# Swapping two quarters of the split activations so that every direct pair product streams a contiguous moving operand

A Trainium2 kernel in raw Bass, reviewed for correctness before it was run.

## The reference

~~~python
import jax, jax.numpy as jnp
from jax import lax
import numpy as np
D_MODEL = 2048
BATCH = 1
SEQ = 512
DEPTH = 1
MEM_LEN = 256
EPS = 1e-6
HG_HEADS = 6
HG_DK = 128
HG_DV = 128
HG_WIDTH = HG_HEADS * HG_DK
HG_CHUNK = 64
DIL_GROUPS = ((128, 1), (512, 4), (2048, 16))
DIL_HEADS_PER_GROUP = 4
DIL_HEADS = DIL_HEADS_PER_GROUP * len(DIL_GROUPS)
DIL_HEAD_DIM = 64
DIL_WIDTH = DIL_HEADS * DIL_HEAD_DIM
DIL_QBLOCK = 128
ALIBI_MAX = 8.0
MEM_HEADS = 4
MEM_HEAD_DIM = 128
MEM_WIDTH = MEM_HEADS * MEM_HEAD_DIM
N_BRANCH = 3
MIX_WIDTH = HG_WIDTH + DIL_WIDTH + MEM_WIDTH
N_IN = 5 * HG_WIDTH + 3 * DIL_WIDTH + MEM_WIDTH + N_BRANCH * D_MODEL
PEER_HEADS = 8
PEER_NKEYS = 128
PEER_N_EXPERTS = PEER_NKEYS * PEER_NKEYS
PEER_HALF = 128
PEER_QDIM = 2 * PEER_HALF
PEER_TOPK = 16
PEER_TBLOCK = 64
kernel_name = "hybrid_hgrn2_dilated_mem_peer_encoder"
def rmsnorm(x, g):
    xf = x.astype(jnp.float32)
    y = xf * lax.rsqrt(jnp.mean(xf * xf, axis=-1, keepdims=True) + EPS)
    return (y * g.astype(jnp.float32)).astype(x.dtype)
def hgrn2_scan(q, k, v, logf):
    B, H, S, dk = q.shape
    dv = v.shape[-1]
    n = S // HG_CHUNK
    def chunks(t):
        return jnp.moveaxis(t.reshape(B, H, n, HG_CHUNK, t.shape[-1]), 2, 0)
    mask = jnp.tril(jnp.ones((HG_CHUNK, HG_CHUNK), dtype=bool))[:, :, None]
    def step(state, inp):
        qc, kc, vc, lf = inp
        b = jnp.cumsum(lf, axis=2)
        o_inter = jnp.einsum('bhtc,bhcv->bhtv', qc * jnp.exp(b), state)
        diff = b[:, :, :, None, :] - b[:, :, None, :, :]
        decay = jnp.exp(jnp.where(mask, diff, -jnp.inf))
        a = jnp.einsum('bhtsc,bhsc->bhts', qc[:, :, :, None, :] * decay, kc)
        o_intra = jnp.einsum('bhts,bhsv->bhtv', a, vc)
        b_last = b[:, :, -1:, :]
        new_state = jnp.exp(b_last[:, :, 0, :])[..., None] * state + jnp.einsum(
            'bhsc,bhsv->bhcv', kc * jnp.exp(b_last - b), vc)
        return new_state, o_inter + o_intra
    init = jnp.zeros((B, H, dk, dv), jnp.float32)
    _, ys = lax.scan(step, init, (chunks(q), chunks(k), chunks(v), chunks(logf)))
    return jnp.moveaxis(ys, 0, 2).reshape(B, H, S, dv)
def dilated_group_attn(q, k, v, slopes, dilation, n_side):
    B, Hg, S, hd = q.shape
    offs = jnp.arange(-n_side, n_side + 1) * dilation
    bias = -slopes[:, None] * jnp.abs(offs).astype(jnp.float32)[None, :]
    scale = hd ** -0.5
    def block(i):
        start = i * DIL_QBLOCK
        qb = lax.dynamic_slice_in_dim(q, start, DIL_QBLOCK, axis=2)
        pos = start + jnp.arange(DIL_QBLOCK)
        idx = pos[:, None] + offs[None, :]
        valid = (idx >= 0) & (idx < S)
        idxc = jnp.clip(idx, 0, S - 1)
        kb = k[:, :, idxc]
        vb = v[:, :, idxc]
        s = jnp.einsum('bhqd,bhqkd->bhqk', qb, kb).astype(jnp.float32) * scale + bias[None, :, None, :]
        s = jnp.where(valid[None, None], s, -1e30)
        lse = jax.nn.logsumexp(s, axis=-1)
        p = jnp.exp(s - lse[..., None]).astype(v.dtype)
        o = jnp.einsum('bhqk,bhqkd->bhqd', p, vb)
        return o, lse
    o, lse = lax.map(block, jnp.arange(S // DIL_QBLOCK))
    o = jnp.moveaxis(o, 0, 2).reshape(B, Hg, S, hd)
    lse = jnp.moveaxis(lse, 0, 2).reshape(B, Hg, S)
    return o, lse
def token_mixer(h, mem_n, w_in, b_gate, lb_f, lb_b, g_hg, w_mem_kv, w_up, w_out):
    B, S, D = h.shape
    f32 = jnp.float32
    sizes = [HG_WIDTH] * 5 + [DIL_WIDTH] * 3 + [MEM_WIDTH] + [D_MODEL] * N_BRANCH
    cuts = np.cumsum(sizes)[:-1].tolist()
    proj = h @ w_in
    (hq, hi, hff, hfb, hgate, dq, dk, dv, mq, gate_cols) = (
        *jnp.split(proj, cuts[:9], axis=-1)[:9], proj[..., cuts[8]:])
    def heads(t, nh, d):
        return t.reshape(B, S, nh, d).transpose(0, 2, 1, 3)
    def forget(z, lb):
        f = lb + (1.0 - lb) * jax.nn.sigmoid(z.astype(f32))
        return heads(1.0 - f, HG_HEADS, HG_DK), heads(jnp.log(f), HG_HEADS, HG_DK)
    q_hg = heads(hq.astype(f32), HG_HEADS, HG_DK)
    v_hg = heads(hi.astype(f32), HG_HEADS, HG_DV)
    k_f, logf_f = forget(hff, lb_f)
    k_b, logf_b = forget(hfb, lb_b)
    o_fwd = hgrn2_scan(q_hg, k_f, v_hg, logf_f)
    flip = lambda t: jnp.flip(t, axis=2)
    o_bwd = flip(hgrn2_scan(flip(q_hg), flip(k_b), flip(v_hg), flip(logf_b)))
    o_hg = o_fwd + o_bwd
    o_hg = o_hg * lax.rsqrt(jnp.mean(o_hg * o_hg, axis=-1, keepdims=True) + EPS) * g_hg.astype(f32)
    o_hg = o_hg.transpose(0, 2, 1, 3).reshape(B, S, HG_WIDTH)
    o_hg = (o_hg * jax.nn.silu(hgate.astype(f32))).astype(h.dtype)
    dq = heads(dq, DIL_HEADS, DIL_HEAD_DIM)
    dk = heads(dk, DIL_HEADS, DIL_HEAD_DIM)
    dv = heads(dv, DIL_HEADS, DIL_HEAD_DIM)
    slopes = jnp.exp2(-ALIBI_MAX * jnp.arange(1, DIL_HEADS + 1, dtype=f32) / DIL_HEADS)
    outs, lses = [], []
    for gi, (window, dil) in enumerate(DIL_GROUPS):
        sl = slice(gi * DIL_HEADS_PER_GROUP, (gi + 1) * DIL_HEADS_PER_GROUP)
        n_side = (window // 2) // dil
        o_g, lse_g = dilated_group_attn(dq[:, sl], dk[:, sl], dv[:, sl], slopes[sl], dil, n_side)
        outs.append(o_g)
        lses.append(lse_g)
    alpha = jax.nn.softmax(jnp.stack(lses, axis=0), axis=0)
    o_dil = jnp.concatenate(
        [alpha[gi][..., None].astype(h.dtype) * outs[gi] for gi in range(len(DIL_GROUPS))], axis=1)
    o_dil = o_dil.transpose(0, 2, 1, 3).reshape(B, S, DIL_WIDTH)
    q_m = heads(mq, MEM_HEADS, MEM_HEAD_DIM)
    kv = mem_n @ w_mem_kv
    M = kv.shape[1]
    k_m = kv[..., :MEM_WIDTH].reshape(B, M, MEM_HEADS, MEM_HEAD_DIM).transpose(0, 2, 1, 3)
    v_m = kv[..., MEM_WIDTH:].reshape(B, M, MEM_HEADS, MEM_HEAD_DIM).transpose(0, 2, 1, 3)
    s_m = jnp.einsum('bhqd,bhkd->bhqk', q_m, k_m).astype(f32) * (MEM_HEAD_DIM ** -0.5)
    p_m = jax.nn.softmax(s_m, axis=-1).astype(v_m.dtype)
    o_mem = jnp.einsum('bhqk,bhkd->bhqd', p_m, v_m).transpose(0, 2, 1, 3).reshape(B, S, MEM_WIDTH)
    gates = jax.nn.sigmoid((gate_cols + b_gate).astype(f32)).reshape(B, S, N_BRANCH, D).astype(h.dtype)
    w_up_hg, w_up_dil, w_up_mem = jnp.split(w_up, [HG_WIDTH, HG_WIDTH + DIL_WIDTH], axis=0)
    merged = (gates[:, :, 0] * (o_hg @ w_up_hg)
              + gates[:, :, 1] * (o_dil @ w_up_dil)
              + gates[:, :, 2] * (o_mem @ w_up_mem))
    return merged @ w_out
def peer_ffn(h, w_q, sub_keys, expert_u, expert_v):
    B, S, D = h.shape
    T = B * S
    xt = h.reshape(T, D)
    q = (xt @ w_q).reshape(T, PEER_HEADS, 2, PEER_HALF)
    s = jnp.einsum('thpc,pnc->thpn', q, sub_keys).astype(jnp.float32)
    top_s, top_i = lax.top_k(s, PEER_TOPK)
    cand_s = top_s[:, :, 0, :, None] + top_s[:, :, 1, None, :]
    cand_i = top_i[:, :, 0, :, None] * PEER_NKEYS + top_i[:, :, 1, None, :]
    kk = PEER_TOPK * PEER_TOPK
    best_s, best_pos = lax.top_k(cand_s.reshape(T, PEER_HEADS, kk), PEER_TOPK)
    expert_idx = jnp.take_along_axis(cand_i.reshape(T, PEER_HEADS, kk), best_pos, axis=-1)
    gate = jax.nn.softmax(best_s, axis=-1).astype(h.dtype)
    nb = T // PEER_TBLOCK
    n_sel = PEER_HEADS * PEER_TOPK
    xb = xt.reshape(nb, PEER_TBLOCK, D)
    ib = expert_idx.reshape(nb, PEER_TBLOCK, n_sel)
    gb = gate.reshape(nb, PEER_TBLOCK, n_sel)
    def block(args):
        xs, idx, g = args
        u_sel = expert_u[idx]
        a = jnp.einsum('tkd,td->tk', u_sel, xs)
        hid = jax.nn.gelu(a, approximate=False) * g
        return jnp.einsum('tk,tkd->td', hid, expert_v[idx])
    out = lax.map(block, (xb, ib, gb))
    return out.reshape(B, S, D)
def setup_inputs(seed: int = 0) -> dict:
    key = jax.random.key(seed)
    ks = jax.random.split(key, 20)
    f32 = jnp.float32
    def nrm(k, shape, scale):
        return jax.random.normal(k, shape, f32) * scale
    D = D_MODEL
    return {
        "x": nrm(ks[0], (BATCH, SEQ, D), 1.0),
        "mem": nrm(ks[1], (BATCH, MEM_LEN, D), 1.0),
        "g_mix": 1.0 + nrm(ks[2], (DEPTH, D), 0.02),
        "w_in": nrm(ks[3], (DEPTH, D, N_IN), D ** -0.5),
        "b_gate": nrm(ks[4], (DEPTH, N_BRANCH * D), 0.02),
        "lb_fwd_logits": nrm(ks[5], (DEPTH + 1, HG_WIDTH), 0.1),
        "lb_bwd_logits": nrm(ks[6], (DEPTH + 1, HG_WIDTH), 0.1),
        "g_hgrn": 1.0 + nrm(ks[7], (DEPTH, HG_DV), 0.02),
        "w_mem_kv": nrm(ks[8], (DEPTH, D, 2 * MEM_WIDTH), D ** -0.5),
        "g_mem": 1.0 + nrm(ks[9], (DEPTH, D), 0.02),
        "w_up": nrm(ks[10], (DEPTH, MIX_WIDTH, D), MIX_WIDTH ** -0.5),
        "w_out": nrm(ks[11], (DEPTH, D, D), D ** -0.5),
        "g_ffn": 1.0 + nrm(ks[12], (DEPTH, D), 0.02),
        "w_peer_q": nrm(ks[13], (DEPTH, D, PEER_HEADS * PEER_QDIM), D ** -0.5),
        "peer_sub_keys": nrm(ks[14], (DEPTH, 2, PEER_NKEYS, PEER_HALF), PEER_HALF ** -0.5),
        "peer_u": nrm(ks[15], (DEPTH, PEER_N_EXPERTS, D), D ** -0.5),
        "peer_v": nrm(ks[16], (DEPTH, PEER_N_EXPERTS, D), 0.5),
        "g_final": 1.0 + nrm(ks[17], (D,), 0.02),
    }
def reference(x, mem, g_mix, w_in, b_gate, lb_fwd_logits, lb_bwd_logits, g_hgrn, w_mem_kv, g_mem,
              w_up, w_out, g_ffn, w_peer_q, peer_sub_keys, peer_u, peer_v, g_final):
    lb_f_all = jnp.cumsum(jax.nn.softmax(lb_fwd_logits.astype(jnp.float32), axis=0), axis=0)
    lb_b_all = jnp.cumsum(jax.nn.softmax(lb_bwd_logits.astype(jnp.float32), axis=0), axis=0)
    for l in range(DEPTH):
        h = rmsnorm(x, g_mix[l])
        mem_n = rmsnorm(mem, g_mem[l])
        x = x + token_mixer(h, mem_n, w_in[l], b_gate[l], lb_f_all[l], lb_b_all[l], g_hgrn[l],
                            w_mem_kv[l], w_up[l], w_out[l])
        x = x + peer_ffn(rmsnorm(x, g_ffn[l]), w_peer_q[l], peer_sub_keys[l], peer_u[l], peer_v[l])
    return rmsnorm(x, g_final)
_drawn_inputs = setup_inputs
def setup_inputs(seed=0):
    import zlib
    import numpy as np
    out = dict(_drawn_inputs(seed))
    spreads = {}
    factors = {'b_gate': 5.08, 'g_hgrn': 14.327, 'g_mem': 7.655, 'g_final': 7.988, 'g_ffn': 3.147}
    for name, (base, spread) in spreads.items():
        noise = np.random.default_rng([zlib.crc32(name.encode()), seed]).standard_normal(out[name].shape)
        drawn = base * np.exp(spread * noise) if base else spread * noise
        out[name] = __import__('jax').numpy.asarray(drawn.astype(out[name].dtype))
    for name, factor in factors.items():
        out[name] = (out[name] * factor).astype(out[name].dtype)
    return out
~~~

## The kernel before

This version passed the check below.

Parts that the change does not touch are left out, as marked.

~~~python
from contextlib import ExitStack
import concourse.bass as bass
from concourse import mybir
ALU = mybir.AluOpType
ACT = mybir.ActivationFunctionType
F32 = mybir.dt.float32
F32R = mybir.dt.float32r
U32 = mybir.dt.uint32
I32 = mybir.dt.int32
AX_X = mybir.AxisListType.X
P = 128
D = 2048
KT = D // P
T = 512
TT = T // P
MEM = 256
MT = MEM // P
EPS = 1e-6
HG = 6
DIL_G = 3
DIL_S = 2
MH = 4
PH = 8
TOPK = 16
NK = 128
LEVELS = [64, 32, 16, 8, 4, 2, 1]
HT = 8
HW = HT * P
DMW = T + 3 * P
NEG = -3.0e38
N_KV = 2 * MH
N_MQ = MH
N_DIL = 3 * DIL_G
N_MEM_GATES = 4
N_DIL_GATES = 4
N_D = N_DIL + N_DIL_GATES
N_HGC = 5
N_HG_GATES = 6
N_H = N_HGC + N_HG_GATES
N_GATE = 3 * KT
C_MQ = N_KV
C_MG = C_MQ + N_MQ
C_D = C_MG + N_MEM_GATES
C_H = C_D + DIL_S * N_D
C_UP = C_H + HG * N_H
C_OUT = C_UP + KT
C_PQ = C_OUT + KT
C_U = C_PQ + 2 * PH
C_V = C_U + NK
HALVES = 2 * (C_V + NK)
U_1, U_2 = 10, 4
TD = T - P
EXTRA = 32
TV = TD - EXTRA
E_GROUPS = P // EXTRA
E_SLOTS = P // E_GROUPS
E_BLOCK = E_SLOTS // 2
TURNS = EXTRA * KT // P
TURN_K = KT // TURNS
DVE_LOWS = 3
TG = TD // P
NE = NK * NK
HID_BLOCK = 16
ROW_BUFS = 3
ROW_LAG = 4
N_INDEX = 16
PAIRS_FROM = U_1 + U_2 + 2
PAIRS = (NK - PAIRS_FROM) // 2
SEVEN = ["11", "s1", "s2", "12", "s3", "s4", "22"]
PAIR_BANKS = [(2, 0, 1, 3), (6, 4, 5, 7)]
TH = T // 2
assert PAIRS % 4 == 0 and 2 * PAIRS_FROM % 4 == 0
assert N_MEM_GATES + DIL_S * N_DIL_GATES + HG * N_HG_GATES == N_GATE
DILATIONS = (1, 4, 16)
REACH = 64
C_ID, C_ONE, C_DM = 0, P, 2 * P
C_SCAN = C_DM + 3 * DMW
C_IOTA = C_SCAN + TT * (P + 1)
C_IO16 = C_IOTA + P
C_SL = C_IO16 + TOPK
NCONST = C_SL + 12
P_MIX, P_MEM, P_FFN, P_FIN = 0, KT, 2 * KT, 3 * KT
P_BG = 4 * KT
P_LBF = P_BG + N_GATE
P_LBB = P_LBF + 2 * HG
P_HG = P_LBB + 2 * HG
NPRM = P_HG + 1
# ... lines 88 to 127 left out
PREPARED_AT = [0, 2, 3, 5, 6, 8, 9, 11]
PREPARED_FIRST = [1, 3, 4, 6, 7, 9, 10, 12]
FIRST_PRODUCT_BANK = [0, 1, 2, 3, 1, 2, 3, 1]
FIRST_DVE_LOWS = [5, 7, 9, 11]
VALUE_BANK = [0, 1, 2] * 5 + [1]
# ... lines 133 to 152 left out
GATHERS = gathers_at()
def rows_added_at(q):
    return [e for what, e in GATHERS.get(q - ROW_LAG, []) if what == "row"]
T_READY = [8, 10, 12]
SCATTERS = [(tt, TOPK * h + k) for h in range(PH) for tt in range(TG) for k in range(TOPK)]
def key_tiles(g, tt):
    return (0, TT) if g == 0 else (tt, tt + 1)
TRIPLES = [(tt, a) for tt in range(TT) for a in range(2)]
# ... lines 161 to 194 left out
def topk_names():
    dve = ["cp"]
    for w, s in ((0, "ma"), (1, "ia"), (None, "mr"), (2, "mb"), (3, "ib")):
        dve += [f"wait{w}"] * (w is not None) + [f"{s}{x}{p}" for x in range(TT) for p in range(2)]
    dve += ["if", "cand"]
    for w, s in ((4, "Ma"), (5, "Ia"), (None, "Mr"), (6, "Mb"), (7, "Ib")):
        dve += [f"wait{w}"] * (w is not None) + [f"{s}{x}" for x in range(TT)]
    return dve + ["sub", "hi", "lo", "hif", "lof", "eq0", "pr0", "out0", "eq1", "pr1", "out1"]
def encoder_block_kernel(nc, x_t, mem_t, const, level_mask, params, sub_keys_t,
                         w_kv, w_in, w_up, w_out, w_pq, w_u, w_v, out_t):
    ctx = ExitStack()
    with ctx:
        def sb(name, shape, dt=F32):
            return ctx.enter_context(nc.sbuf_tensor(name, shape, dt))
        def sem(name):
            return ctx.enter_context(nc.semaphore(name))
        def dram(name, shape):
            return nc.dram_tensor(name, shape, F32, kind="Internal").ap()
# ... lines 213 to 221 left out
        wlo = [sb(f"w_lo{s}", [P, HT, P], F32R) for s in range(4)]
        x_split = sb("x_split", [P, 2, KT, T], F32R)
        xhi, xlo = x_split[:, 0], x_split[:, 1]
        early_a = sb("early_mix_or_gates", [P, 2, T])
        early_b = sb("early_mix_or_one_hots", [P, 6, T])
# ... lines 227 to 233 left out
        WA = 15400
# ... lines 235 to 242 left out
        psum = ctx.enter_context(nc.psum_tensor("banks", [P, 8, T], F32))
# ... lines 244 to 281 left out
        gates_added = [sem(f"gates_added{t}") for t in range(TG)]
        gelu_out = [sem(f"gelu_out{b}") for b in range(2)]
        residual_in = [sem(f"residual_in{k}") for k in range(KT // 2)]
        gates_read = [sem(f"gate_matrix_in{b}") for b in range(2)]
        gelu_in = [sem(f"gelu_in{b}") for b in range(4)]
        hid_product = sem("hid_product")
        hid_hi = sem("hid_hi")
        hid_lo = sem("hid_lo")
        y_added = sem("y_added")
        result_out = sem("result_out")
        v_moved = [sem(f"v_moved{b}") for b in range(4)]
        sparse_index = sem("sparse_index")
        act_in = [sem(f"act_in{b}") for b in range(P // HID_BLOCK)]
        rows_in = [sem(f"rows_in{b}") for b in range(ROW_BUFS)]
        rows_added = sem("rows_added")
        extra_out = sem("extra_tokens_out")
        extra_in = sem("extra_tokens_in")
        extra_act_in = [sem(f"extra_act_in{b}") for b in range(2)]
        value_low = sem("value_low_by_dve")
        extra_hid = sem("extra_hid")
        extra_saved = sem("extra_sums_saved")
        extra_turned = sem("extra_sums_turned")
        sparse_saved = sem("sparse_saved")
        sparse_turned = sem("sparse_turned")
        t_step = sem("quarter_sum_step")
        t_hi = sem("quarter_sum_hi")
        t_lo = sem("quarter_sum_lo")
        pair_sum = sem("pair_weight_sum")
        pair_hi = sem("pair_hi")
        pair_lo = sem("pair_lo")
        pair_done = sem("pair_product_done")
        pair_copied = sem("pair_sum_copied_to_next_bank")
        pair_out = sem("pair_result_step")
        pair_gelu = sem("pair_gelu")
        squared = [sem(f"squared{r}") for r in range(4)]
        summed = [sem(f"squares_summed{r}") for r in range(4)]
        norm_constants = sem("norm_constants")
        means = sem("means_of_squares")
        norm = [tuple(Steps(sem(f"norm_{e}{r}"), n) for e, n in zip(("act", "dve"), norm_names(r)))
                for r in range(4)]
        odd_low = {r: Steps(sem(f"norm_pool{r}"), [f"lo{k}" for k in range(1, KT, 2)]) for r in (0, 2)}
        mp, md, ma = (Steps(sem(f"mem_{e}"), n) for e, n in zip(("pe", "dve", "act"), mem_names()))
        dp, dd, da = (Steps(sem(f"dil_{e}"), n, b) for e, n, b in zip(("pe", "dve", "act"), dil_names(), (0, 1, 0)))
        hp, hd, ha = (Steps(sem(f"hg_{e}"), n, b) for e, n, b in zip(("pe", "dve", "act"), hg_names(), (0, 1, 0)))
        UP = ["bg", "m1", "m2", "m3", "a1", "a2"]
        up = Steps(sem("merge_dve"), UP, 2 * len(UP))
        tk = Steps(sem("topk_dve"), topk_names(), 1)
        def by_class(v):
            return v.rearrange("p (u s r) -> p r s u", r=4, s=4)
        def in_order(v):
            return v.rearrange("p (r s u) -> p r s u", r=4, s=4)
        def dil_scores(g):
            return bank[2] if g == 0 else bank[3][:, P * (g - 1):P * g]
        def dil_turned(g):
            return bank[4] if g == 0 else bank[7][:, P * (g - 1):P * g]
# ... lines 337 to 372 left out
        nrm = a(T)
        mhi = xlo[:, :, 0:MEM]
        mlo = xlo[:, :, MEM:2 * MEM]
        a = Area()
        qm = a(MH, T)
# ... lines 378 to 509 left out
        def _(sp):
# ... lines 511 to 539 left out
            def load_pair(i):
# ... lines 541 to 543 left out
                if isinstance(i, int) and i == 0:
                    for s, name in enumerate(("11", "12", "21", "22")):
                        sp.wait_ge(w_lo_made, 2 * (C_U + PAIRS_FROM) + s - 3)
                        load(name, s)
                else:
# ... lines 549 to 687 left out
        def _(act):
            A = nc.scalar
            def round_half(q, s, first=False):
                act.wait_ge(w_loaded[s], 16 * q + 16)
                if not first:
                    act.wait_ge(half_done, 4 * q + (s - 3))
                A.activation(whi[s][:], raw[s][:], ACT.Copy).then_inc(w_hi_made, 1)
            def ahead(n, i, per, part):
                m = 2 * n + 4 + part
# ... lines 697 to 747 left out
            for c in range(N_KV):
# ... lines 749 to 751 left out
                chunk_ready(c, 0, 2)
                A.activation(kvm[:, c], acc[c % 2][:, 0:MEM], ACT.Copy).then_inc(acc_free, 1)
                ahead(c, 0, 2, 1)
                if c < 3:
# ... lines 756 to 763 left out
            with act.Fori(0, N_MQ // 2) as i:
                for u in range(2):
                    ahead(C_MQ + u, i, 2, 0)
                    chunk_ready(C_MQ + u, i, 2)
                    A.activation(qm[:, 2 * i + u], acc[u][:], ACT.Copy).then_inc(acc_free, 1)
                    ahead(C_MQ + u, i, 2, 1)
            def gate_chunk_out(n, i, per, b, waited):
                act.wait_ge(gate_out[b], waited + 16)
                A.activation(gst[:, b], acc[n % 2][:], ACT.Copy).then_inc(acc_free, 1)
            def gate_store(n, i, per, b, tile):
                act.wait_ge(acc_free, i * per + (n + 3))
# ... lines 775 to 843 left out
            def hg_head(p, v, last=False):
# ... lines 845 to 847 left out
                for c in range(N_HGC - 1):
# ... lines 849 to 852 left out
                    if c == 0:
                        hd.wait_iterations(act, i)
                        A.activation(hq, a_[:], ACT.Copy).then_inc(acc_free, 1)
                    elif c == 1:
                        A.activation(hv, a_[:], ACT.Copy).then_inc(acc_free, 1)
                    else:
                        A.activation(hf[:, c - 2], a_[:], ACT.Sigmoid).then_inc(acc_free, 1)
# ... lines 860 to 920 left out
            def mix_high(k):
                if k in (0, HT):
                    act.wait_ge(mix_in[k // HT], 32 if k == 0 else 16)
                if k == KT - 1:
                    hd.wait(act, "o2", HG - 1)
                A.activation(xhi[:, k], mix_tile(k), ACT.Copy).then_inc(mix_hi, 1)
            with act.Fori(0, HG // 2 - 1) as p:
                for v in range(2):
# ... lines 929 to 938 left out
            def merge_tile(u, i, last):
                if not last:
                    up.wait_iterations(act, 2 * i + u)
                    act.dma_start(gt[:, 1 - u], gate_cols[2 * i + (u + 1)]).then_inc(gate_in[1 - u], 16)
# ... lines 943 to 945 left out
                for b in range(3):
                    A.activation(gt[:, u, b], gt[:, u, b], ACT.Sigmoid, bias=bgc[:, u, b:b + 1]).then_inc(gates_made, 1)
                if not last:
                    ahead(C_UP + u, i, 2, 1)
            E2 = KT // 2 - 1
# ... lines 951 to 956 left out
            for k in range(KT):
                up.wait(act, "a2", KT - 2 if k < KT - 1 else KT - 1)
                if k == 0:
                    act.wait_ge(half_done, 2 * C_OUT)
                A.activation(xhi[:, k], merged[:, k], ACT.Copy).then_inc(merged_hi, 1)
                if k == 1:
                    ahead(C_UP + 1, E2, 2, 1)
            def out_tile(u, i, last):
                if not last:
                    act.wait_ge(out_read, 2 * i + u + 2)
                    act.dma_start(xres[:, 1 - u], x_t[:, 2 * i + (u + 1)]).then_inc(xres_in[1 - u], 16)
# ... lines 968 to 981 left out
            for k in range(KT):
                norm_hi(2, y[:, k], k, xhi[:, k])
            norm[2][1].wait(act, f"lo{KT - 2}")
            odd_low[2].wait(act, f"lo{KT - 1}")
            def save_scores(u, i):
                act.wait_ge(score_done, 2 * i + (u + 1))
                A.activation(scores[:, :, 2 * i + u], bank[2 + u][:].rearrange("p (a b) -> p a b", a=TT), ACT.Copy)\
                    .then_inc(score_saved, 1)
            def query_chunk(u, i):
                chunk_ready(C_PQ + u, i, 2)
                A.activation(qpt[:, u], acc[u][:], ACT.Copy).then_inc(acc2_free, 1)
                ahead(C_PQ + u, i, 2, 1)
            ahead(C_PQ, 0, 2, 0)
# ... lines 995 to 998 left out
            with act.Fori(1, PH) as i:
# ... lines 1000 to 1004 left out
                query_chunk(1, i)
            def expert_chunk(c, i, per, beside=None, after=None, staging=eg):
                n = C_U + c
                u = c % 2
                ahead(n, i, per, 0)
                if beside is not None:
                    beside()
                chunk_ready(n, i, per)
                if after is not None:
                    after()
                act.wait_ge(gelu_out[u], i * (8 * per) + 16 * (c // 2) + 16)
                A.activation(staging[:, u], acc[n % 2][:], ACT.Gelu).then_inc(acc2_free, 1)
                ahead(n, i, per, 1)
                act.wait_ge(acc2_free, i * per + (2 * PH + c + 3))
                act.dma_start(act_dram[i * per + c], staging[:, u]).then_inc(gelu_out[u], 16)
            def expert_chunks(first, count, staging=eg):
                with act.Fori(0, count // 2) as i:
                    for u in range(2):
                        expert_chunk(first + u, i, 2, staging=staging)
            expert_chunk(0, 0, 2, lambda: save_scores(1, PH - 1), staging=early_a)
            expert_chunk(1, 0, 2, staging=early_a)
            expert_chunks(2, U_1 - 2)
            tk.wait_iterations(act, PH)
            A.activation(sel[:, 2], sel[:, 2], ACT.Exp).then_inc(gate_exp, 1)
            expert_chunks(U_1, U_2)
            def operand_hi(i, u, name):
                n = operand_number(i, u, name)
                if name in raw_of:
                    act.wait_ge(w_loaded[raw_of[name]], 64 * i + 16 * (pair_load + u) + 16)
                else:
                    act.wait_ge(pair_sum, 16 * i + (4 * (u + 1) + int(name[1])))
                if isinstance(n, int) and n <= 4:
                    act.wait_ge(half_done, 2 * (C_U + PAIRS_FROM) + n - 4)
                else:
                    act.wait_ge(pair_done, n - 4)
                A.activation(whi[operand_slot(u, name)][:], operand_source(name), ACT.Copy).then_inc(pair_hi, 1)
            def last_chunk_ahead(c, names, beside=None):
                operand_hi(0, 0, names[0])
                if beside is not None:
                    beside()
                chunk_ready(C_U + c, 0, 2)
                act.wait_ge(gelu_out[c % 2], 16 * (c // 2) + 16)
                A.activation(eg[:, c % 2], acc[c % 2][:], ACT.Gelu).then_inc(acc2_free, 1)
                operand_hi(0, 0, names[1])
                act.wait_ge(acc2_free, 2 * PH + c + 3)
                act.dma_start(act_dram[c], eg[:, c % 2]).then_inc(gelu_out[c % 2], 16)
            def quarter_sums_hi():
                for k, n in enumerate(("t1", "t2", "t4")):
                    act.wait_ge(t_step, T_READY[k])
                    A.activation(operand_t[n][:, :, 0], summed_t[n], ACT.Copy).then_inc(t_hi, 1)
            def third_sum_hi():
                act.wait_ge(half_done, 2 * (C_U + PAIRS_FROM) - 1)
                A.activation(xhi[:, 0:HT, TH:T], xlo[:, 0:HT, 0:TH], ACT.Copy).then_inc(t_hi, 1)
                act.wait_ge(t_hi, 4)
                for k in range(2):
                    A.activation(xlo[:, 4 * k:4 * k + 4, 0:TH], t3_parts[k], ACT.Copy).then_inc(t_hi, 1)
            quarter_sums_hi()
            last_chunk_ahead(PAIRS_FROM - 2, ("11", "s1"))
            last_chunk_ahead(PAIRS_FROM - 1, ("s2", "12"), third_sum_hi)
            def load_gates(s, r):
                act.dma_start(gsb[:, r, :, 0:TV], gates_dram[bass.ds(8 * s + 4 * r, 4)][:, :, 0:TV].rearrange("j p t -> p j t"))\
                    .then_inc(gates_read[r], 16)
            def load_gelu(s, k):
                act.dma_start(agb[:, k % 4, 0:TV], act_dram[8 * s + k, :, 0:TV]).then_inc(gelu_in[k % 4], 16)
            def hidden(s, k, half):
                act.wait_ge(hid_product, 8 * s + (k + 1))
                A.activation(xhi[:, 8 * half + k, 0:TV], product_at(s, k), ACT.Copy).then_inc(hid_hi, 1)
            def gelu_after_product(k):
                act.wait_ge(hid_product, k + 1)
                load_gelu((k + 4) // 8, (k + 4) % 8)
                if k % 4 == 3:
                    load_gates(1, k // 4)
            def value_hi(s):
                act.wait_ge(w_loaded[s], 16 * (2 * C_V // 4) + 16)
                act.wait_ge(pair_done, 7 * PAIRS - 3 + s)
                A.activation(whi[s][:], raw[s][:], ACT.Copy).then_inc(w_hi_made, 1)
            def pair(i, u, last=False):
                a, b, c, d = PAIR_BANKS[u % 2]
                def done(j):
                    act.wait_ge(pair_done, 28 * i + (7 * u + j))
                def result(j):
                    act.wait_ge(pair_out, 24 * i + (6 * (u + 2) + j))
                def gelu(v):
                    A.activation(v, v, ACT.Gelu).then_inc(pair_gelu, 1)
                def copy(into, of):
                    A.activation(into, bank[of][:], ACT.Copy).then_inc(pair_copied, 1)
                following = (i + 1, 0) if u == 3 else (i, u + 1)
                done(1)
                copy(bank[b][:], a)
                operand_hi(i, u, "s3")
                done(2)
                copy(shared_parts.rearrange("p z t -> p (z t)"), d)
                operand_hi(i, u, "s4")
                done(3)
                copy(bank[c][:], b)
# ... lines 1100 to 1125 left out
                else:
                    operand_hi(*following, "s2")
                    operand_hi(*following, "12")
                result(6)
                gelu(eg.rearrange("p a b -> p (a b)")[:, TH:3 * TH])
                if last:
                    value_hi(3)
# ... lines 1133 to 1141 left out
            def sub_block(s, par, prepare, more):
                for x in range(KT):
# ... lines 1144 to 1153 left out
                    if isinstance(s, int) and s == 15:
                        if x == 0:
                            act.wait_ge(rows_added, E_SLOTS + P)
                            for c in range(4):
                                A.activation(saved[:, T * c:T * c + T], bank[4 + c], ACT.Copy).then_inc(sparse_saved, 1)
                        if x < KT - 4:
                            round_half((2 * C_V + KT * s + x + 4) // 4, (x + 4) % 4)
# ... lines 1161 to 1181 left out
        def _(dve):
            V = nc.vector
# ... lines 1184 to 1396 left out
            def hg_head(pair, v, last=False):
# ... lines 1398 to 1417 left out
                def level_diff(l):
                    L = LEVELS[l]
# ... lines 1420 to 1435 left out
                for l in range(7):
                    L = LEVELS[l]
# ... lines 1438 to 1498 left out
            def mix_low(k):
                dve.wait_ge(mix_hi, k + 1)
                V.tensor_tensor(xlo[:, k], mix_tile(k), xhi[:, k], ALU.subtract).then_inc(mix_lo, 1)
            with dve.Fori(0, HG // 2 - 1) as pair:
                for v in range(2):
# ... lines 1504 to 1510 left out
            def merged_low(k):
                dve.wait_ge(merged_hi, k + 1)
                V.tensor_tensor(xlo[:, k], merged[:, k], xhi[:, k], ALU.subtract).then_inc(merged_lo, 1)
            def merge_tile(u, i, last=False):
                j = 2 * i + u
# ... lines 1516 to 1653 left out
            def quarter(v, a_, b):
                return v[:, HT * a_:HT * a_ + HT, TH * b:TH * b + TH]
            (h11, h12, h21, h22), (l11, l12, l21, l22) = ([quarter(v, a_, b) for a_ in range(2) for b in range(2)]
                                                          for v in (xhi, xlo))
            other = spare_t
            quarter_step(V.tensor_tensor(other, l22, l12, ALU.subtract))
            for k, part in enumerate(t3_parts):
                four = slice(4 * k, 4 * k + 4)
                quarter_step(V.tensor_tensor(part, h22[:, four], h12[:, four], ALU.subtract))
                quarter_step(V.tensor_tensor(part, part, other[:, four], ALU.add))
            t1, t2, t4 = (summed_t[n] for n in ("t1", "t2", "t4"))
            quarter_step(V.tensor_tensor(other, l12, l11, ALU.subtract))
# ... lines 1666 to 1674 left out
            for k, n in enumerate(("t1", "t2", "t4")):
                dve.wait_ge(t_hi, k + 1)
                V.tensor_tensor(operand_t[n][:, :, 1], summed_t[n], operand_t[n][:, :, 0], ALU.subtract).then_inc(t_lo, 1)
            def third_sum_low():
                for k in range(2):
                    dve.wait_ge(t_hi, 5 + k)
                    V.tensor_tensor(xlo[:, 4 * k:4 * k + 4, TH:T], t3_parts[k], xlo[:, 4 * k:4 * k + 4, 0:TH],
                                    ALU.subtract).then_inc(t_lo, 1)
            def weights_in(i, u, *names):
                for n in names:
                    dve.wait_ge(w_loaded[raw_of[n]], 64 * i + 16 * (pair_load + u) + 16)
            def weight_sum(i, u, k):
                a11, a12, a21, a22 = (raw[s][:] for s in range(4))
                if k == 1:
                    weights_in(i, u, "21", "22")
                    ins = V.tensor_tensor(sums["s1"], a21, a22, ALU.add)
                if k == 2:
                    weights_in(i, u, "11")
                    dve.wait_ge(pair_sum, 16 * i + (4 * (u + 1) + 1))
                    ins = V.tensor_tensor(sums["s2"], sums["s1"], a11, ALU.subtract)
                if k == 3:
                    ins = V.tensor_tensor(sums["s3"], a11, a21, ALU.subtract)
                if k == 4:
                    weights_in(i, u, "12")
                    ins = V.tensor_tensor(sums["s4"], a12, sums["s2"], ALU.subtract)
                ins.then_inc(pair_sum, 1)
            def operand_lo(i, u, name):
                dve.wait_ge(pair_hi, operand_number(i, u, name))
                s = operand_slot(u, name)
                V.tensor_tensor(wlo[s][:], operand_source(name), whi[s][:], ALU.subtract).then_inc(pair_lo, 1)
            weight_sum(0, 0, 1)
            weight_sum(0, 0, 2)
            operand_lo(0, 0, "11")
            weight_sum(0, 0, 3)
            operand_lo(0, 0, "s1")
            operand_lo(0, 0, "s2")
            third_sum_low()
            operand_lo(0, 0, "12")
            def pair(i, u, last=False):
                a, b, c, _ = (bank[n][:].rearrange("p (z t) -> p z t", z=2) for n in PAIR_BANKS[u % 2])
                def done(j):
                    dve.wait_ge(pair_done, 28 * i + (7 * u + j))
                def result(j):
                    dve.wait_ge(pair_out, 24 * i + (6 * (u + 2) + j))
                def stored(n):
                    dve.wait_ge(gelu_out[n], 64 * i + 16 * (PAIRS_FROM // 2 + u) + 16)
                def add(out, x, y_):
                    V.tensor_tensor(out, x, y_, ALU.add).then_inc(pair_out, 1)
                def add_halves(out, banks):
                    V.reduce_sum(out, banks.rearrange("p z t -> p t z"), AX_X).then_inc(pair_out, 1)
                def c12():
                    done(6)
                    add(shared_parts, shared_parts, c)
                    result(4)
                    add(quads[:, 0, 1], shared_parts[:, 0], shared_parts[:, 1])
                following = (i + 1, 0) if u == 3 else (i, u + 1)
                weight_sum(i, u, 4)
                operand_lo(i, u, "s3")
                operand_lo(i, u, "s4")
                operand_lo(i, u, "22")
                if last:
                    dve.sem_inc(w_lo_made, 4 * PAIRS)
                    for k in range(4):
                        product(0, k)
                done(4)
                stored(0)
                add_halves(quads[:, 0, 0], a)
                if not last:
                    operand_lo(*following, "11")
                done(5)
# ... lines 1745 to 1757 left out
                else:
# ... lines 1759 to 1761 left out
                    c12()
                    operand_lo(*following, "s2")
                    weight_sum(*following, 3)
                done(7)
                add_halves(quads[:, 1, 0], b)
                if not last:
                    operand_lo(*following, "12")
            def product(s, k):
# ... lines 1770 to 1772 left out
                dve.wait_ge(gelu_in[k % 4], 32 * s + 16 * (k // 4 + 1))
                if not isinstance(s, int) or s > 0:
                    dve.wait_ge(hid_lo, 8 * s + k)
                elif k >= 4:
# ... lines 1777 to 1779 left out
            def low_part(s, k, half):
                dve.wait_ge(hid_hi, 8 * s + (k + 1))
                V.tensor_tensor(xlo[:, 8 * half + k, 0:TV], product_at(s, k), xhi[:, 8 * half + k, 0:TV], ALU.subtract)\
                    .then_inc(hid_lo, 1)
            with dve.Fori(0, PAIRS // 4 - 1) as i:
# ... lines 1785 to 1788 left out
            def add_row(n):
                dve.wait_ge(rows_in[n % ROW_BUFS], 16 * (n // ROW_BUFS) + 16)
                e = n - E_SLOTS
                if e < 0 and n % E_BLOCK == 0:
                    block = slice(n, n + E_BLOCK)
                    dve.wait_ge(extra_act_in[n // E_BLOCK], 16 * E_BLOCK)
                    V.tensor_tensor(extra_hidden[:, block], extra_act[:, block], extra_gate[:, block], ALU.mult)\
# ... lines 1796 to 1802 left out
                if e >= 0 and e % HID_BLOCK == 0:
                    block = slice(e, e + HID_BLOCK)
                    dve.wait_ge(act_in[e // HID_BLOCK], 16 * HID_BLOCK)
                    V.tensor_tensor(hid_sparse[:, block], act_sparse[:, block], gate_sparse[:, block], ALU.mult)\
# ... lines 1807 to 1851 left out
        def _(pe):
            M = nc.tensor
            def pe_loop(first, end):
                return nc.Fori(first, end, engines=bass.OrderedEngineSet([mybir.EngineType.PE]), hint_back_edge=True)
            def half(m, s, out, tiles, k0, first, last, his=xhi, los=xlo, ready=None, width=T, low=None):
                if low is None:
                    pe.wait_ge(w_lo_made, m + 1)
# ... lines 1859 to 1900 left out
            def tiles_split(r):
                return lambda k: (odd_low[r] if r in odd_low and k % 2 else norm[r][1]).wait(pe, f"lo{k}")
            pe.wait_ge(consts_in, 32)
            pe.wait_ge(norm_constants, 2)
# ... lines 1905 to 2031 left out
            def hg_head(p, v):
# ... lines 2033 to 2044 left out
                for x in range(2 * N_HG_GATES + 2):
# ... lines 2046 to 2077 left out
                    if x == 12:
                        hd.wait(pe, "sb0", i)
                        for tt in range(TT):
                            o = bank[6][:, P * tt:P * tt + P]
                            cols = slice(P * tt, P * tt + P)
                            if tt:
                                M.matmul(o, hst[:, 0, tt - 1], hqs[:, 0, cols], start=True, stop=False)
                            if tt < TT - 1:
                                M.matmul(o, hst[:, 1, tt], hqs[:, 1, cols], start=(tt == 0), stop=False)
                            ins = M.matmul(o, hvn[:, tt], ham[:, tt], start=False, stop=True)
                        hp.done(ins, "o")
# ... lines 2089 to 2107 left out
            for x, u, halves in ((0, 0, 1), (0, 1, 0), (1, 0, 2), (1, 1, 1)):
                merge_half(u, 0, x, halves, None if u else lambda k: pe.wait_ge(mix_lo, k + 1))
            with pe.Fori(1, KT // 2) as i:
                for u in range(2):
                    for x in range(2):
                        merge_half(u, i, x)
            up.wait(pe, "m3", KT - 2)
            first_pair(C_OUT, lambda k: pe.wait_ge(merged_lo, k + 1))
            with pe.Fori(1, KT // 2) as i:
                for u in range(2):
# ... lines 2118 to 2122 left out
            def scores_of(u, i):
                pe.wait_ge(acc2_free, 2 * i + (u + 3))
                if u or not isinstance(i, int):
                    pe.wait_ge(score_saved, 2 * i + u)
                for tt in range(TT):
# ... lines 2128 to 2143 left out
                    for u in range(2):
                        n = C_U + first + u
                        take_acc2(n, i, 2)
                        for x in range(2):
                            chunk_half(n, i, 2, x)
            take_acc2(C_U, 0, 2)
            for x in range(2):
                chunk_half(C_U, 0, 2, x)
                if x == 0:
                    scores_of(1, PH - 1)
            take_acc2(C_U + 1, 0, 2)
            chunk(C_U + 1, 0, 2)
            expert_chunks(2, PAIRS_FROM - 2)
            for n in PAIR_BANKS[1][1:3]:
                M.matmul(bank[n][:], xhi[:, KT - 1, 0:P], xhi[:, KT - 1], start=True, stop=True)
            def product_of(i, u, name, into, moving, fresh=False):
                pe.wait_ge(pair_lo, operand_number(i, u + 1, name))
                s = operand_slot(u, name)
                first_half = bank[into][:, 0:TH]
                both = bank[into][:].rearrange("p (z t) -> p z t", z=2)
                for k in range(HT):
                    M.matmul(both, whi[s][:, k], moving(k), start=fresh and k == 0, stop=False, skip_group_check=True)
                    ins = M.matmul(first_half, wlo[s][:, k], moving(k)[:, 0], start=False, stop=k == HT - 1,
                                   skip_group_check=True)
                ins.then_inc(pair_done, 1)
            def sum_of(n):
                return lambda k: operand_t[n][:, k]
            def beside(v):
                return lambda k: v[:, k].rearrange("p (z t) -> p z t", z=2)
            def apart(cols):
                return lambda k: x_split[:, :, HT + k, cols]
            def pair(i, u):
                a, b, c, d = PAIR_BANKS[u % 2]
                def copied(j):
                    pe.wait_ge(pair_copied, 12 * i + (3 * u + j))
                pe.wait_ge(pair_out, 24 * i + (6 * u + 6))
                pe.wait_ge(t_hi, 4)
                product_of(i, u, "11", a, beside(xhi), fresh=True)
                pe.wait_ge(t_lo, 1)
                product_of(i, u, "s1", d, sum_of("t1"), fresh=True)
                pe.wait_ge(t_lo, 2)
                copied(1)
                product_of(i, u, "s2", b, sum_of("t2"))
                product_of(i, u, "12", a, apart(slice(0, TH)))
                pe.wait_ge(t_lo, 5)
                copied(3)
                product_of(i, u, "s3", b, beside(xlo))
                product_of(i, u, "s4", c, apart(slice(TH, T)))
                pe.wait_ge(pair_out, 24 * i + (6 * (u + 2) + 2))
                product_of(i, u, "22", b, sum_of("t4"))
            with pe_loop(0, PAIRS // 4 - 1) as i:
                for u in range(4):
                    pair(i, u)
            for u in range(4):
                pair(PAIRS // 4 - 1, u)
            pe.sem_inc(half_done, 4 * PAIRS)
            pe.wait_ge(acc2_free, 2 * PH + PAIRS_FROM + 2)
            def low_of(s, x):
                by_dve, by_pool = lows_before(s, x)
                if (x in FIRST_DVE_LOWS) if isinstance(s, int) and s == 0 else (x < DVE_LOWS):
                    return value_low, by_dve + 1
                return w_lo_made, by_pool + (2 * C_V + 1)
            def sub_block_products(s, par):
                first = isinstance(s, int) and s == 0
                for x in range(KT):
                    used = [v for v in range(x - KT, x) if VALUE_BANK[v % KT] == VALUE_BANK[x]][-1]
                    if not first or used >= 0:
                        pe.wait_ge(y_added, KT * s + (used + 1))
                    if not first and x == 0:
                        pe.wait_ge(hid_lo, 8 * s + 8)
                    if isinstance(s, int) and s == 15 and x == 2:
                        pe.wait_ge(sparse_saved, 4)
                        for k in range(KT):
                            ins = M.transpose(y_sparse[:, P * k:P * k + P], saved[:, P * k:P * k + P], ident)
                        ins.then_inc(sparse_turned, 1)
# ... lines 2219 to 2226 left out
                    half(m, (2 * C_V + x) % 4, value_bank(x)[:, 0:TV], list(range(8)), 8 * par, True, True, width=TV, low=low_of(s, x),
                         ready=(lambda k: pe.wait_ge(hid_lo, k + 1)) if first and x == 0 else None)\
                        .then_inc(half_done, 1)
            sub_block_products(0, 0)
# ... lines 2231 to 2260 left out
def kernel(**inputs):
# ... lines 2262 to 2265 left out
    a = {k: np.asarray(v) for k, v in inputs.items()}
    def cols(v):
        return v.reshape(-1, P).T
    def rows(v):
# ... lines 2270 to 2289 left out
    const, mask = _constants()
    prm = np.concatenate([cols(a["g_mix"][0]), cols(a["g_mem"][0]), cols(a["g_ffn"][0]), cols(a["g_final"]),
                          cols(a["b_gate"][0])]
                         + [cols(a[n][l]) for n in ("lb_fwd_logits", "lb_bwd_logits") for l in range(2)]
# ... lines 2294 to 2304 left out
    args = [nc.dram_tensor(n, x.shape, _mybir.dt.from_np(x.dtype), kind="ExternalInput").ap()
            for n, x in arrays.items()]
    out = nc.dram_tensor("out_t", [KT, P, T], _mybir.dt.float32, kind="ExternalOutput").ap()
# ... lines 2308 to 2312 left out
~~~

## The change

Two of the pair products, "12" and "s4", read their high and low parts from two distant halves of `x_split`. The change exchanges the low parts of quarter 21 with the high parts of quarter 22, using `t3_parts` as temporary space, so that tiles 8 to 15 hold high and low side by side in one row. ScalarE saves the lows, VectorE moves the highs, and ScalarE writes the lows to their new place. `beside` then serves all four direct operands, and TensorE waits for the exchange before product "12".

~~~diff
--- before.py
+++ after.py
@@ -305,8 +305,11 @@
         sparse_turned = sem("sparse_turned")
         t_step = sem("quarter_sum_step")
         t_hi = sem("quarter_sum_hi")
         t_lo = sem("quarter_sum_lo")
+        lows_saved = sem("last_tiles_lows_saved")
+        highs_moved = sem("last_tiles_highs_moved")
+        lows_moved = sem("last_tiles_lows_moved")
         pair_sum = sem("pair_weight_sum")
         pair_hi = sem("pair_hi")
         pair_lo = sem("pair_lo")
         pair_done = sem("pair_product_done")
@@ -1037,15 +1040,21 @@
                     act.wait_ge(half_done, 2 * (C_U + PAIRS_FROM) + n - 4)
                 else:
                     act.wait_ge(pair_done, n - 4)
                 A.activation(whi[operand_slot(u, name)][:], operand_source(name), ACT.Copy).then_inc(pair_hi, 1)
-            def last_chunk_ahead(c, names, beside=None):
+            def save_lows():
+                for k in range(2):
+                    act.wait_ge(t_lo, 4 + k)
+                    A.activation(t3_parts[k], xlo[:, HT + 4 * k:HT + 4 * k + 4, 0:TH], ACT.Copy).then_inc(lows_saved, 1)
+            def last_chunk_ahead(c, names, beside=None, behind=None):
                 operand_hi(0, 0, names[0])
                 if beside is not None:
                     beside()
                 chunk_ready(C_U + c, 0, 2)
                 act.wait_ge(gelu_out[c % 2], 16 * (c // 2) + 16)
                 A.activation(eg[:, c % 2], acc[c % 2][:], ACT.Gelu).then_inc(acc2_free, 1)
+                if behind is not None:
+                    behind()
                 operand_hi(0, 0, names[1])
                 act.wait_ge(acc2_free, 2 * PH + c + 3)
                 act.dma_start(act_dram[c], eg[:, c % 2]).then_inc(gelu_out[c % 2], 16)
             def quarter_sums_hi():
@@ -1059,9 +1068,12 @@
                 for k in range(2):
                     A.activation(xlo[:, 4 * k:4 * k + 4, 0:TH], t3_parts[k], ACT.Copy).then_inc(t_hi, 1)
             quarter_sums_hi()
             last_chunk_ahead(PAIRS_FROM - 2, ("11", "s1"))
-            last_chunk_ahead(PAIRS_FROM - 1, ("s2", "12"), third_sum_hi)
+            last_chunk_ahead(PAIRS_FROM - 1, ("s2", "12"), third_sum_hi, save_lows)
+            for k in range(2):
+                act.wait_ge(highs_moved, k + 1)
+                A.activation(xhi[:, HT + 4 * k:HT + 4 * k + 4, TH:T], t3_parts[k], ACT.Copy).then_inc(lows_moved, 1)
             def load_gates(s, r):
                 act.dma_start(gsb[:, r, :, 0:TV], gates_dram[bass.ds(8 * s + 4 * r, 4)][:, :, 0:TV].rearrange("j p t -> p j t"))\
                     .then_inc(gates_read[r], 16)
             def load_gelu(s, k):
@@ -1708,8 +1720,12 @@
             weight_sum(0, 0, 3)
             operand_lo(0, 0, "s1")
             operand_lo(0, 0, "s2")
             third_sum_low()
+            for k in range(2):
+                four = slice(HT + 4 * k, HT + 4 * k + 4)
+                dve.wait_ge(lows_saved, k + 1)
+                V.tensor_copy(xlo[:, four, 0:TH], xhi[:, four, TH:T]).then_inc(highs_moved, 1)
             operand_lo(0, 0, "12")
             def pair(i, u, last=False):
                 a, b, c, _ = (bank[n][:].rearrange("p (z t) -> p z t", z=2) for n in PAIR_BANKS[u % 2])
                 def done(j):
@@ -2167,29 +2183,28 @@
                                    skip_group_check=True)
                 ins.then_inc(pair_done, 1)
             def sum_of(n):
                 return lambda k: operand_t[n][:, k]
-            def beside(v):
-                return lambda k: v[:, k].rearrange("p (z t) -> p z t", z=2)
-            def apart(cols):
-                return lambda k: x_split[:, :, HT + k, cols]
+            def beside(v, first):
+                return lambda k: v[:, first + k].rearrange("p (z t) -> p z t", z=2)
             def pair(i, u):
                 a, b, c, d = PAIR_BANKS[u % 2]
                 def copied(j):
                     pe.wait_ge(pair_copied, 12 * i + (3 * u + j))
                 pe.wait_ge(pair_out, 24 * i + (6 * u + 6))
                 pe.wait_ge(t_hi, 4)
-                product_of(i, u, "11", a, beside(xhi), fresh=True)
+                product_of(i, u, "11", a, beside(xhi, 0), fresh=True)
                 pe.wait_ge(t_lo, 1)
                 product_of(i, u, "s1", d, sum_of("t1"), fresh=True)
                 pe.wait_ge(t_lo, 2)
                 copied(1)
                 product_of(i, u, "s2", b, sum_of("t2"))
-                product_of(i, u, "12", a, apart(slice(0, TH)))
+                pe.wait_ge(lows_moved, 2)
+                product_of(i, u, "12", a, beside(xhi, HT))
                 pe.wait_ge(t_lo, 5)
                 copied(3)
-                product_of(i, u, "s3", b, beside(xlo))
-                product_of(i, u, "s4", c, apart(slice(TH, T)))
+                product_of(i, u, "s3", b, beside(xlo, 0))
+                product_of(i, u, "s4", c, beside(xlo, HT))
                 pe.wait_ge(pair_out, 24 * i + (6 * (u + 2) + 2))
                 product_of(i, u, "22", b, sum_of("t4"))
             with pe_loop(0, PAIRS // 4 - 1) as i:
                 for u in range(4):
~~~

## The check

The check is the build for the chip, then a run in the instruction-level simulator with its race detector on. The run must end, and the outputs must be finite and agree with the reference within bounds. The ways it can end:

A. it passes
B. a data race: two accesses to the same memory (SBUF, PSUM or DRAM) that nothing orders, a PSUM bank conflict among them
C. a semaphore race: a wait that different increments can meet, or an increment or clear that is not ordered with a wait and can change what the wait sees
D. deadlock or hang: instructions wait on each other for ever, whether the build finds the cycle, the simulator stops, or the run times out
E. NaN or inf turns up in an output or on the way
F. wrong values: finite, but they differ from the reference by more than the check allows
G. a read of memory that was never written or still holds another tile's data, or an access out of bounds
H. the build refuses the kernel: no space, an operand or instruction that the hardware rules do not allow, or a check of the builder such as low-precision accumulation
I. the chip stops the program with an error

## The review, before the run

**Layout after the exchange.** "12" needs (h21, l21). `beside(xhi, HT)` gives `xhi[:, 8+k, 0:256]`, which is h21, and `xhi[:, 8+k, 256:512]`, which now holds l21. "s4" needs (h22, l22). `beside(xlo, HT)` gives the moved h22 and the untouched l22. The values are right, and copying numbers already rounded to F32R loses nothing.

**Order inside the exchange.** `t_lo` gets three increments from t1, t2 and t4, then one per `third_sum_low` step. `act.wait_ge(t_lo, 4 + k)` therefore waits until VectorE has read `t3_parts[k]`. VectorE overwrites l21 after `lows_saved`, and ScalarE overwrites h22 after `highs_moved`. ScalarE's write and later read of `t3_parts[k]` are ordered through those two semaphores. Safe.

**Deadlock.** ScalarE runs `operand_hi` "s2", `third_sum_hi`, the gelu, `save_lows`, `operand_hi` "12", then the last copies. VectorE needs `pair_hi` for "s2" and `t_hi` 5 and 6, all issued before `save_lows`. Its new copies need only `lows_saved`, and `operand_lo` "12" comes after them. TensorE's `pe.wait_ge(lows_moved, 2)` depends on no later product. No cycle. The count stays at 2, so later trips pass.

**Last expert chunk against the overwrites.** Its second half reads tiles 8 to 15. `save_lows` runs after `chunk_ready(C_U + c, 0, 2)`, which should cover both halves (`half_done` 2*(C_U+PAIRS_FROM)). VectorE inherits that through `lows_saved`. Safe for the chunk itself.

**Least trusted place: the two matmuls after the last chunk.** TensorE then issues, for banks 4 and 5:

`M.matmul(bank[n][:], xhi[:, KT - 1, 0:P], xhi[:, KT - 1], start=True, stop=True)`

- The moving operand is all 512 columns of xhi tile 15. These matmuls carry no increment and follow the last chunk's final `half_done` increment in TensorE's order.
- Before the change nothing wrote tiles 8 to 15 of xhi in this phase, since `third_sum_hi` writes only `xhi[:, 0:HT, TH:T]`. Reading tile 15 needed no signal.
- The new copy with k = 1 writes `xhi[:, 12:16, 256:512]`, which includes columns 256 to 511 of tile 15.

Looking for an edge from these matmuls to that write:
- TensorE's next increment is `pair_done` 1, at the end of product "11".
- ScalarE's waits in this phase before the write are `t_step`, `half_done`, `pair_sum`, `gelu_out`, `t_hi`, `t_lo`, `w_loaded`, `acc2_free` and `highs_moved`. `operand_hi(0, 0, "12")` is operand 4, so it takes the `half_done` branch at 2*(C_U+PAIRS_FROM). The last chunk satisfies that before the two matmuls run.
- VectorE before `highs_moved` waits on `t_step`, weights, `pair_sum`, `pair_hi`, `t_hi` and `lows_saved`, none of which follows from `pair_done`.
- `lows_moved` orders TensorE's later reads after the write. It does nothing for these earlier reads.

So a TensorE read and a ScalarE write of the same SBUF bytes are unordered. In time the read probably comes first, and the results in those banks look like initialisation only, so values would likely be right. A detector that follows semaphores should still object. The Trainium skill's architecture overview says engines run in parallel and synchronise only through semaphores.

**Smaller doubts.** The allocation of `t3_parts` is not shown. Its life now extends past `third_sum_low`, so an alias with `sums["s4"]`, for example, would be another race. Three more semaphores must fit. The tensor shapes match: [P, 4, 256] on both sides of every copy.

A 13%, B 78%, C 1%, D 2%, E 1%, F 2%, G 1%, H 2%, I 0%

Forecast: B

## The result

The version failed with a data race.

~~~text
RaceCondition: Single-core race (core 0)
WRITE(x_split) without proper synchronization with prior op READ(x_split) which is PE instruction #9058, but this WRITE is only synchronized with PE instructions through #9056.
Prior Instruction I-18330 :  PE Matmult out=[dt.float32@banks_set+2560:[[4096, 128], [1, 512]]] in=[dt.float32r@x_split_set+7680:[[16384, 128], [1, 512]], dt.float32r@x_split_set+7680:[[16384, 128], [1, 128]]] start_tensor_calc=True stop_tensor_calc=True tile_size=(128, 128) tile_position=(0, 0) 
Current Instruction I-6811 : ACT Activation wait:S[last_tiles_highs_moved]>=2 out=[dt.float32r@x_split_set+6400:[[16384, 128], [512, 4], [1, 256]]] in=[dt.float32@early_mix_or_one_hots_set+1024:[[3072, 128], [1, 1024]], 0, 1, 0] func=ActivationFunctionType.Copy  update:S[last_tiles_lows_moved]++1
~~~

## The repair

A later version passed the same check. Against the failing version:

~~~diff
--- before.py
+++ after.py
@@ -2163,21 +2163,21 @@
                         for x in range(2):
                             chunk_half(n, i, 2, x)
             take_acc2(C_U, 0, 2)
             for x in range(2):
                 chunk_half(C_U, 0, 2, x)
                 if x == 0:
                     scores_of(1, PH - 1)
             take_acc2(C_U + 1, 0, 2)
             chunk(C_U + 1, 0, 2)
-            expert_chunks(2, PAIRS_FROM - 2)
             for n in PAIR_BANKS[1][1:3]:
                 M.matmul(bank[n][:], xhi[:, KT - 1, 0:P], xhi[:, KT - 1], start=True, stop=True)
+            expert_chunks(2, PAIRS_FROM - 2)
             def product_of(i, u, name, into, moving, fresh=False):
                 pe.wait_ge(pair_lo, operand_number(i, u + 1, name))
                 s = operand_slot(u, name)
                 first_half = bank[into][:, 0:TH]
                 both = bank[into][:].rearrange("p (z t) -> p z t", z=2)
                 for k in range(HT):
                     M.matmul(both, whi[s][:, k], moving(k), start=fresh and k == 0, stop=False, skip_group_check=True)
                     ins = M.matmul(first_half, wlo[s][:, k], moving(k)[:, 0], start=False, stop=k == HT - 1,
                                    skip_group_check=True)
~~~

## Why

**The fault.** Two TensorE reads that had needed no signal came to need one. After the last expert chunk, TensorE runs a loop over banks 4 and 5, since `PAIR_BANKS[1][1:3]` of (6, 4, 5, 7) is (4, 5):

`M.matmul(bank[n][:], xhi[:, KT - 1, 0:P], xhi[:, KT - 1], start=True, stop=True)`

Each matmul streams all 512 columns of xhi tile 15 and increments no semaphore. The change then adds this copy on ScalarE:

`A.activation(xhi[:, HT + 4 * k:HT + 4 * k + 4, TH:T], t3_parts[k], ACT.Copy).then_inc(lows_moved, 1)`

**Matching the message.**
- A row of `x_split` holds 2 * 16 * 512 = 16384 elements, and xhi comes first. The read at 7680 is 15 * 512, which is tile 15.
- Its output at 2560 is 5 * 512, which is bank 5, so it is the second matmul of the loop.
- The write at 6400 is 12 * 512 + 256, in four runs of 256 at step 512. That is `xhi[:, 12:16, 256:512]`, the copy with k = 1, and its wait is for `last_tiles_highs_moved` to reach 2.
- The overlap is columns 256 to 511 of tile 15. The copy with k = 0 writes tiles 8 to 11 and does not touch it. The stationary operand is columns 0 to 127 and is not touched either.

**Why nothing orders them.** ScalarE's last news of TensorE before the copy is `half_done`. With C_U = 156 and `PAIRS_FROM` = 16, the total after the last chunk is 2 * (156 + 16) = 344. `chunk_ready` and `operand_hi` for "12" appear to wait for that value (`chunk_ready` and `operand_number` are in lines left out).

The increment to 344 sits on work issued before the two matmuls. This fits the message: synchronised through #9056, while the read is #9058. The bank 4 matmul is then presumably #9057.

TensorE's next increment is `pair_done` 1, at the end of product "11", and no wait before the copy depends on it. `highs_moved` and `lows_saved` carry VectorE and ScalarE progress, and nothing of TensorE's past `half_done` 344. `lows_moved` orders TensorE's later reads and says nothing of these earlier ones.

**The repair.** It moves the call `expert_chunks(2, PAIRS_FROM - 2)` below the two-matmul loop, and nothing else. The matmuls now come before the chunks' matmuls in TensorE's stream. Each later `half_done` increment follows them, and matmuls complete in program order. ScalarE's existing waits thereby cover the tile 15 reads. This is a true ordering and does not merely silence the check; the exchange itself is unchanged.

**What the two matmuls are for.** The repair must keep their effect. They appear to set the written bits over banks 4 and 5. ScalarE later fills those banks with `copy(bank[b][:], a)` and `copy(bank[c][:], b)`, and products with `fresh` left False add onto them. The Trainium skill's PSUM page says ScalarE writes do not change those bits. Issued earlier, the bits survive so long as no `start=True` matmul narrower than these lands in banks 4 or 5 meanwhile. The passing run supports that; the definition of `acc` is left out.

**Not settled.** The run stopped at the first race, so it says nothing by itself of the code after it. The later version's pass shows that the exchange, its three semaphores and the life of `t3_parts` hold up under this check. Waiting for `pair_done` 1 before the k = 1 copy should also order the pair; not run.

## On a chip

Harm is unlikely. By the code, the two matmuls follow the last chunk directly while the write waits for a gelu, two saves and VectorE's copies; and even a mixed read would only put finite values into banks 4 and 5, which ScalarE overwrites before products add to them. This rests on the code and on the PSUM page's account of the written bits; no chip run is shown, and no semaphore guarantees the order.

## The review in hindsight

The review was right, down to the pair of instructions. The deciding step was to ask who else reads the newly written region, beyond the products the change edits: "Before the change nothing wrote tiles 8 to 15 of xhi in this phase", so "Reading tile 15 needed no signal."

It then listed ScalarE's and VectorE's waits before the k = 1 copy and found that TensorE's next increment is `pair_done` 1, on which none of them depends. The tool's offsets, 7680 for the read and 6400 for the write, are the tile and columns it named.

It also separated the direction of the new semaphore: `lows_moved` protects reads after the write, not reads before it. Its side doubts, an alias of `t3_parts` and room for three semaphores, were not borne out, since the later version keeps both and passes.

## What to carry to other kernels

When a change starts to write a buffer that was read-only in some phase, list every reader of those bytes in that phase, including short matmuls that only prepare PSUM banks, and find for each that must come before the write a completion increment that the writer waits for, directly or through another engine. A matmul with no increment of its own needs a later completion increment on TensorE, whose matmuls complete in program order, or an explicit drain with a signal after it, to cover it; work issued after the last such increment that the writer waits for, directly or through another engine, is not ordered before the write by that wait. Where its position is free, moving such a matmul ahead of matmuls whose completion increment the writer already waits for can order it without a new semaphore.
